# A change to a kernel

A Trainium2 kernel in Tile. Each change is traced through the code before it is run; then its result is given, and at the end why.

## The inputs

From the reference program:

~~~python
D_MODEL = 1024
BATCH = 1
SEQ = 256
DEPTH = 1
HEAD_DIM = 64
N_HEADS = D_MODEL // HEAD_DIM
N_HEADS_SB = N_HEADS // 2
N_HEADS_DIL = N_HEADS - N_HEADS_SB
D_SB = N_HEADS_SB * HEAD_DIM
D_DIL = N_HEADS_DIL * HEAD_DIM
DIL_PATTERNS = ((128, 1), (512, 4), (2048, 16))
BLOCK = 128
N_BUCKETS = 32
MAX_DISTANCE = 2048
N_EXPERTS = 16
N_GROUPS = 4
EXPERTS_PER_GROUP = N_EXPERTS // N_GROUPS
TOP_K = 2
D_FF_EXPERT = 1024
ALPHA = (2.0 * DEPTH) ** 0.25
BETA = (8.0 * DEPTH) ** -0.25
LN_EPS = 1e-5
NEG_INF = -1e30
kernel_name = "hymba_style_sb_dilated_grouped_moe_deepnorm"
_drawn_inputs = setup_inputs
def setup_inputs(seed: int = 0) -> dict:
    key = jax.random.key(seed)
    ks = jax.random.split(key, 20)
    f32 = jnp.float32
    d = D_MODEL
    s_in = d ** -0.5
    nrm = lambda k, shape: jax.random.normal(k, shape, f32)
    x = nrm(ks[0], (BATCH, SEQ, d))
    def qkv_cols(k, width):
        kq, kk, kv = jax.random.split(k, 3)
        return [nrm(kq, (DEPTH, d, width)) * s_in,
                nrm(kk, (DEPTH, d, width)) * s_in,
                nrm(kv, (DEPTH, d, width)) * (s_in * BETA)]
    w_in = jnp.concatenate(qkv_cols(ks[1], D_SB) + qkv_cols(ks[2], D_DIL), axis=-1)
    g_sb = 1.0 + 0.05 * nrm(ks[3], (DEPTH, D_SB))
    g_dil = 1.0 + 0.05 * nrm(ks[4], (DEPTH, D_DIL))
    w_out = nrm(ks[5], (DEPTH, d, d)) * (s_in * BETA)
    ln1_g = 1.0 + 0.05 * nrm(ks[6], (DEPTH, d))
    ln1_b = 0.02 * nrm(ks[7], (DEPTH, d))
    ln2_g = 1.0 + 0.05 * nrm(ks[8], (DEPTH, d))
    ln2_b = 0.02 * nrm(ks[9], (DEPTH, d))
    rel_bias = 0.5 * nrm(ks[10], (N_BUCKETS, N_HEADS_DIL))
    w_router = nrm(ks[11], (d, N_EXPERTS)) * s_in
    b_router = 0.01 * nrm(ks[12], (N_EXPERTS,))
    w_gate = nrm(ks[13], (DEPTH, N_EXPERTS, d, D_FF_EXPERT)) * s_in
    w_up = nrm(ks[14], (DEPTH, N_EXPERTS, d, D_FF_EXPERT)) * (s_in * BETA)
    w_down = nrm(ks[15], (DEPTH, N_EXPERTS, D_FF_EXPERT, d)) * (D_FF_EXPERT ** -0.5 * BETA)
    return {"x": x, "w_in": w_in, "g_sb": g_sb, "g_dil": g_dil, "w_out": w_out,
            "ln1_g": ln1_g, "ln1_b": ln1_b, "ln2_g": ln2_g, "ln2_b": ln2_b,
            "rel_bias": rel_bias, "w_router": w_router, "b_router": b_router,
            "w_gate": w_gate, "w_up": w_up, "w_down": w_down}
def setup_inputs(seed=0):
    import zlib
    import numpy as np
    out = dict(_drawn_inputs(seed))
    spreads = {}
    factors = {'ln2_b': 2.858, 'b_router': 6.426, 'g_sb': 2.72}
    for name, (base, spread) in spreads.items():
        noise = np.random.default_rng([zlib.crc32(name.encode()), seed]).standard_normal(out[name].shape)
        drawn = base * np.exp(spread * noise) if base else spread * noise
        out[name] = __import__('jax').numpy.asarray(drawn.astype(out[name].dtype))
    for name, factor in factors.items():
        out[name] = (out[name] * factor).astype(out[name].dtype)
    return out
~~~

## The kernel

This version passes the check below.

~~~python
import math
from collections import defaultdict
from contextlib import ExitStack
from functools import partial
import numpy as np
import concourse.bass as bass
import concourse.tile as tile
from concourse import bacc, bass_utils, mybir
from concourse.bass import ds
from concourse._compat import with_exitstack
F32 = mybir.dt.float32
I32 = mybir.dt.int32
AF = mybir.ActivationFunctionType
ALU = mybir.AluOpType
AX = mybir.AxisListType
D = 1024
T = 256
NT = T // 128
DH = 64
HG = 8
NP = HG // 2
NB = 32
MAX_DIST = 2048
PATTERNS = ((128, 1), (512, 4), (2048, 16))
E = 16
GRP = 4
EPG = E // GRP
FF = 1024
CAP = 64
ALPHA = 2.0 ** 0.25
LN_EPS = 1e-5
RMS_EPS = 1e-6
NEG = -1e30
C_ID, C_IOTA, C_EPS, C_N = 0, 128, 192, 194
R_EL, R_GW, R_LT, R_N = 0, 64, 80, 208
A_BD, A_MASK, A_REL, A_N = 0, 128, 512, 896
def constants():
    i = np.arange(128)
    c = np.zeros((128, C_N), np.float32)
    c[:, C_ID:C_ID + 128] = np.eye(128)
    c[:, C_IOTA:C_IOTA + CAP] = np.arange(1, CAP + 1)[None, :]
    c[:, C_EPS] = RMS_EPS
    c[:, C_EPS + 1] = LN_EPS
    r = np.zeros((128, R_N), np.float32)
    e = np.arange(EPG)
    r[:, R_EL:R_EL + 64] = np.tile((e[None, :] < e[:, None]).reshape(-1), GRP)[None, :]
    r[:, R_GW:R_GW + E] = np.repeat(np.arange(GRP, 0, -1), EPG)[None, :]
    r[:, R_LT:R_LT + 128] = i[:, None] < i[None, :]
    a = np.zeros((128, A_N), np.float32)
    a[:, A_BD:A_BD + 128] = (i[:, None] // DH == i[None, :] // DH) / DH
    strict = np.where(i[None, :] < i[:, None], 0.0, NEG)
    a[:, A_MASK:A_MASK + 384] = np.concatenate([strict, np.zeros((128, 128)), strict], 1)
    rel = a[:, A_REL:]
    d = 255 - np.arange(384)
    dp = np.maximum(d, 0)
    exact = NB // 2
    large = exact + (np.log(np.maximum(dp, 1).astype(np.float32) / np.float32(exact))
                     / np.float32(math.log(MAX_DIST / exact)) * (NB - exact)).astype(np.int32)
    bucket = np.where(dp < exact, dp, np.minimum(large, NB - 1))
    rel[bucket, np.arange(384)] = 1.0
    n = sum(((d >= 0) & (d <= w) & (d % r_ == 0)).astype(np.int32) for w, r_ in PATTERNS)
    rel[NB] = np.where(n > 0, np.log(np.maximum(n, 1).astype(np.float64)), NEG)
    return c, r, a
EARLY = 18
LATE = 3
ONCE = 2
W_IN, W_OUT = 12, 4
ALONE, PAIRED = 2, 96
FIRST = 8
LATER = 40
CUT = 128
PIECES = ((4, 4, 4, 4, 4), (4, 4, 4, 4, 2))
LAG = 3
BANKS = {"mm": 3, "z": 2, "tr": 1, "om": 2}
SPARE = 6
@with_exitstack
def trunk(ctx: ExitStack, tc: tile.TileContext, x, w_in, g_sb, g_dil, w_out, ln1_g, ln1_b, ln2_g, ln2_b,
          rel_bias, w_router, b_router, w_gate, w_up, w_down, cst_d, rou_d, att_d, out):
    nc = tc.nc
    x, out = x[0], out[0]
    w_in, w_out = w_in[0], w_out[0]
    w_exp = [w_gate[0], w_up[0], w_down[0]]
    def pool(stack, name, bufs=1, **kw):
        return stack.enter_context(tc.tile_pool(name=name, bufs=bufs, reuse_waits="tile", **kw))
    base = pool(ctx, "base")
    dram = pool(ctx, "dram", space=bass.MemoryType.DRAM)
    ps = pool(ctx, "ps", space=bass.MemoryType.PSUM)
    def bank(name):
        return ps.tile([128, 512], F32, name=name, bufs=BANKS[name])
    def follow(i, after, reason):
        tc.add_manual_dep(i.ins, after.ins.name, mybir.DependencyInfo(mybir.DependencyClass.NoSync,
                                                                      mybir.DependencyReason.DATA), reason=reason)
    late = []
    def slot(i):
        p = base if i < EARLY or i == EARLY + LATE else late[0]
        return p.tile([128, 2, D], F32, name=f"s{i}")
    OT, YS = EARLY + LATE, EARLY + LATE + 1
    def load_win(i, col, parts=(4, 4), between={}):
        src = w_in[:, col:col + 512].rearrange("(j p) f -> p j f", j=8)
        halves = [slot(2 * i + h).rearrange("p a b -> p (a b)").rearrange("p (j f) -> p j f", j=4) for h in range(2)]
        j = 0
        for n in parts:
            if j in between:
                between[j]()
            nc.sync.dma_start(halves[j // 4][:, j % 4:j % 4 + n], src[:, j:j + n])
            j += n
        return lambda j: halves[j // 4][:, j % 4]
    def warm(p, a, n, after=None):
        for i in range(n):
            i = nc.tensor.matmul(p[:, 0:128], a, a, start=True, stop=True)
            if after:
                follow(i, after, "in the wait that comes next")
    xs = base.tile([128, NT, D], F32, name="xs")
    cst = base.tile([128, C_N], F32, name="cst")
    def load_x(t, c):
        nc.sync.dma_start(xs[:, t, c * 512:(c + 1) * 512], x[t * 128:(t + 1) * 128, c * 512:(c + 1) * 512])
    load_x(0, 0)
    nc.scalar.dma_start(cst, cst_d)
    nc.scalar.preload_act_table_set("natural_log_exp_and_others")
    c_vs = load_win(0, 1024, (1, 1, 2, 2, 2), {2: lambda: load_x(0, 1)})
    load_x(1, 0)
    load_x(1, 1)
    ident = cst[:, C_ID:C_ID + 128]
    iota = cst[:, C_IOTA:C_IOTA + CAP]
    eps_rms = cst[:, C_EPS:C_EPS + 1]
    eps_ln = cst[:, C_EPS + 1:C_EPS + 2]
    ln_col = base.tile([128, 2, 8], F32, name="ln_col")
    ln1 = base.tile([128, 2, D], F32, name="ln1")
    pos1 = base.tile([128, NT, E], F32, name="pos1")
    gate = base.tile([128, NT, E], F32, name="gate")
    gate_ov = base.tile([128, NT, E], F32, name="gate_ov")
    cnt_i = base.tile([128, E], I32, name="cnt_i")
    most_i = base.tile([128, 1], I32, name="most_i")
    def picked(pair, t):
        pick = late[0].tile([128, 2, CAP], F32, name=f"pick{t}", bufs=1)
        i = nc.vector.tensor_tensor(pick, iota[:, None, :].to_broadcast([128, 2, CAP]),
                                    pos1[:, t, 2 * pair:2 * pair + 2][:, :, None].to_broadcast([128, 2, CAP]),
                                    op=ALU.is_equal)
        if pair:
            follow(i, turned[-1], "the pair before has been gathered")
        return pick.rearrange("p a b -> p (a b)")
    def gather(xp, t):
        pick = picked(0, t)
        for j in range(8):
            nc.tensor.matmul(xp[j // 4][:, j % 4 * 128:(j % 4 + 1) * 128], xs[:, t, j::8], pick,
                             start=t == 0 and j % 4 == 0, stop=t == NT - 1 and j % 4 == 3, skip_group_check=True)
    def turned_back(dst, src, j):
        return nc.vector.tensor_scalar(dst, src, ln_col[:, 0, j:j + 1], ln_col[:, 1, j:j + 1],
                                       op0=ALU.mult, op1=ALU.add)
    turned = []
    def by_model():
        return late[0].tile([128, 8, 128], F32, name="xg", bufs=1)
    def gathered(xp):
        xg = by_model()
        for j in range(8):
            turned.append(turned_back(xg[:, j], xp[j // 4][:, j % 4 * 128:(j % 4 + 1) * 128], j))
        return xg
    seq = [(e, m, j) for e in range(E) for m in range(3) for j in range(8)]
    starts = [*range(0, ALONE, 2), *range(ALONE + 1, PAIRED, 2), *range(PAIRED, len(seq), 2)]
    todo = [seq[n:n + 1 if n == PAIRED - 1 else n + 2] for n in starts]
    todo[-16:] = todo[-12:-4] + [[(e, 2, 2 * q)] for q in range(4) for e in (E - 2, E - 1)]
    order, rest = [], []
    ring = {}
    def source(e, m):
        return w_exp[m][e].rearrange("(p j) f -> p j f", j=8)
    def load_columns(s, e, q):
        s = s.rearrange("p a b -> p (a b)").rearrange("p (j f) -> p j f", j=8)
        src = source(e, 2)[:, :, q * 256:(q + 1) * 256]
        def part(s, src, lo, hi, n):
            for j in range(0, 8, n):
                nc.sync.dma_start(s[:, j:j + n, lo:hi], src[:, j:j + n, lo:hi])
        split = 256 - CUT if q == 3 else 256
        part(s, src, 0, split, PIECES[e - E][q])
        if e == E - 2:
            rest.append((s, src))
        elif split < 256:
            part(*rest[-1], split, 256, PIECES[0][4])
            part(s, src, split, 256, PIECES[1][4])
        return s
    def load(g, i, s=None):
        s = slot(i) if s is None else s
        e, m, j = g[0]
        if e >= E - 2 and m == 2:
            ring[e, j // 2] = load_columns(s, e, j // 2)
            return
        if len(g) == 2 and g[1] == (e, m, j + 1):
            nc.sync.dma_start(s, source(e, m)[:, j:j + 2])
        else:
            for a, (e, m, j) in enumerate(g):
                nc.sync.dma_start(s[:, a], source(e, m)[:, j])
        for a, row in enumerate(g):
            ring[row] = s[:, a], i if a == len(g) - 1 else None
    def load_next(i):
        if todo:
            load(todo.pop(0), i)
        else:
            order.append(i)
    def taken(row, refill=True):
        i = ring.pop(row)[1]
        if refill and i is not None and i < EARLY + LATE:
            load_next(i)
        return i
    def widened(p, row, xg, i):
        w = ring[row][0].rearrange("p (q c r) -> p c q r", c=2, r=4)
        j = row[2]
        for c in range(2):
            nc.tensor.matmul(p[c * CAP:(c + 1) * CAP], xg[:, j, i * CAP:(i + 1) * CAP], w[:, c],
                             start=j == 0, stop=j == 7)
    def ln_rows(dst, g, b):
        for i, v in enumerate((g, b)):
            nc.gpsimd.dma_start(dst[0:1, i], v)
            nc.gpsimd.partition_broadcast(dst[:, i], dst[0:1, i])
    with ExitStack() as mix:
        p_o = pool(mix, "p_o", side="right")
        oT = slot(OT).rearrange("p a b -> p (a b)").rearrange("p (n t) -> p n t", n=2 * NP)
        rou = p_o.tile([128, R_N], F32, name="rou")
        wr = p_o.tile([128, 8, E], F32, name="wr")
        br = p_o.tile([128, E], F32, name="br")
        g_row = p_o.tile([3 * HG, 128], F32, name="g_row")
        gT = p_o.tile([128, 3 * HG], F32, name="gT")
        ones = p_o.tile([128, 128], F32, name="ones")
        nc.vector.memset(ones, 1.0)
        warm(bank("tr"), ones, 6)
        with ExitStack() as att:
            sb = pool(att, "p_x", side="right")
            wk = pool(att, "att", 2)
            xT = sb.tile([128, 8, T], F32, name="xT")
            ac = wk.tile([128, A_N], F32, name="ac", bufs=1)
            nc.sync.dma_start(ac, att_d)
            nc.sync.dma_start(g_row[0:4], g_sb.rearrange("o (t p) -> (o t) p", p=128))
            nc.sync.dma_start(g_row[4:8], g_dil.rearrange("o (t p) -> (o t) p", p=128))
            nc.sync.dma_start(g_row[8:16], ln1_g.rearrange("o (t p) -> (o t) p", p=128))
            nc.sync.dma_start(g_row[16:24], ln1_b.rearrange("o (t p) -> (o t) p", p=128))
            rb = wk.tile([128, HG], F32, name="rb", bufs=1)
            nc.gpsimd.memset(rb, 0.0)
            nc.gpsimd.memset(rb[32:33], 1.0)
            nc.sync.dma_start(rb[0:NB], rel_bias)
            c_qs, c_ks = [load_win(i, c) for i, c in ((1, 0), (2, 512))]
            nc.sync.dma_start(wr, w_router.rearrange("(j p) e -> p j e", p=128))
            nc.sync.dma_start(br, bass.AP(tensor=b_router.tensor, offset=b_router.offset, ap=[[0, 128], [1, E]]))
            nc.sync.dma_start(ln_col[:, 0], ln1_g.rearrange("o (p j) -> (o p) j", j=8))
            nc.sync.dma_start(ln_col[:, 1], ln1_b.rearrange("o (p j) -> (o p) j", j=8))
            nc.sync.dma_start(rou, rou_d)
            ln_rows(ln1, ln1_g, ln1_b)
            nc.vector.tensor_scalar(ln1[:, 1], ln1[:, 1], ALPHA, None, op0=ALU.mult)
            c_vd, c_qd, c_kd = [load_win(i, c) for i, c in ((3, 2560), (4, 1536), (5, 2048))]
            wo = []
            for k in range(W_OUT):
                s = slot(W_IN + k)
                nc.sync.dma_start(s, w_out[k * 256:(k + 1) * 256].rearrange("(k p) d -> p k d", p=128))
                wo.append(s)
            def turn_x(t, j4):
                p = bank("mm")
                for j in range(4):
                    d = (j4 * 4 + j) * 128
                    i = nc.tensor.transpose(p[:, j * 128:(j + 1) * 128], xs[:, t, d:d + 128], ident)
                if t == j4 == 0:
                    warm(bank("tr"), ones, 3, i)
                dst = xT[:, j4 * 4:j4 * 4 + 4, t * 128:(t + 1) * 128]
                nc.any.tensor_copy(dst, p.rearrange("p (j k) -> p j k", j=4))
            turns = {(0, 0): (0, 0), (0, 2): (0, 1), (0, 7): (1, 0), (1, 2): (1, 1)}
            def values(w):
                v = sb.tile([128, NT, 512], F32, name="vv", bufs=2)
                for t in range(NT):
                    p = bank("mm")
                    for j in range(8):
                        if w is c_vs and (t, j) in turns:
                            turn_x(*turns[t, j])
                        nc.tensor.matmul(p, xT[:, j, t * 128:(t + 1) * 128], w(j), start=j == 0, stop=j == 7)
                    nc.any.tensor_copy(v[:, t], p)
                return v
            def keyed(w, i, name, scale, back=False):
                p = bank("mm")
                for j in range(8):
                    nc.tensor.matmul(p[:, 0:T], w(j)[:, i * 128:(i + 1) * 128], xT[:, j], start=j == 0, stop=j == 7)
                r = wk.tile([128, T], F32, name=name)
                if scale:
                    src = p[:, 0:T].rearrange("p (t q) -> p t q", t=NT)
                    nc.scalar.activation(r.rearrange("p (t q) -> p t q", t=NT), src[:, :, ::-1] if back else src,
                                         AF.Copy, scale=DH ** -0.5)
                else:
                    nc.vector.tensor_copy(r, p[:, 0:T])
                return r
            def logits(q, k):
                zs = [bank("z")[:, 0:384] for hh in range(2)]
                for lo, hi, kn in ((0, 128, 128), (128, 384, 256)):
                    for hh in range(2):
                        r = slice(hh * DH, (hh + 1) * DH)
                        t = lo // 128
                        nc.tensor.matmul(zs[hh][:, lo:hi], q[r, t * 128:(t + 1) * 128], k[r, 0:kn],
                                         start=True, stop=True)
                return zs
            def transposed(a, back=False):
                p = bank("tr")[:, 0:384]
                for b in range(3):
                    nc.tensor.transpose(p[:, b * 128:(b + 1) * 128], a[:, b * 128:(b + 1) * 128], ident)
                r = wk.tile([128, 384], F32, name="aT")
                src = p.rearrange("p (b q) -> p b q", b=3)
                i = nc.scalar.copy(r.rearrange("p (b q) -> p b q", b=3), src[:, :, ::-1] if back else src)
                return r, i
            def stick(z):
                zm = wk.tile([128, 384], F32, name="zm")
                nc.vector.tensor_tensor(zm, z, ac[:, A_MASK:A_MASK + 384], op=ALU.add)
                l = wk.tile([128, 384], F32, name="l")
                nc.vector.scalar_tensor_tensor(l, zm, -1.0, zm, op0=ALU.mult, op1=ALU.min)
                nc.scalar.activation(l, l, AF.Exp)
                nc.scalar.activation(l, l, AF.Ln, bias=1.0)
                nc.vector.scalar_tensor_tensor(l, zm, 0.0, l, op0=ALU.max, op1=ALU.add)
                s = wk.tile([128, 384], F32, name="s")
                for lo, hi in ((0, 128), (128, 384)):
                    nc.vector.tensor_tensor_scan(s[:, lo:hi][:, ::-1], l[:, lo:hi][:, ::-1],
                                                 zero.to_broadcast([128, hi - lo]), 0.0, op0=ALU.add, op1=ALU.add)
                nc.vector.tensor_tensor(s, zm, s, op=ALU.subtract)
                nc.scalar.activation(s, s, AF.Exp)
                return transposed(s)
            vec_d = dram.tile([HG, 384], F32, name="vec_d")
            def bias_vector():
                pvec = bank("mm")
                nc.tensor.matmul(pvec[0:HG, 0:384], rb, ac[:, A_REL:A_REL + 384], start=True, stop=True)
                vec = wk.tile([HG, 384], F32, name="vec", bufs=1)
                nc.scalar.copy(vec, pvec[0:HG, 0:384])
                nc.gpsimd.dma_start(vec_d, vec)
                pg = bank("mm")
                nc.tensor.transpose(pg[:, 0:3 * HG], g_row, ident[0:3 * HG, 0:3 * HG])
                nc.vector.tensor_copy(gT, pg[:, 0:3 * HG])
            def bias(h):
                f = wk.tile([128, 256], F32, name="f")
                nc.gpsimd.dma_start(f, bass.AP(tensor=vec_d.tensor, offset=vec_d.offset + h * 384,
                                               ap=[[1, 128], [1, 256]]))
                return f
            def dilated(z, f):
                st = wk.tile([128, 6], F32, name="st")
                l = wk.tile([128, 384], F32, name="l")
                s = wk.tile([128, 384], F32, name="s")
                spans = ((0, 128), (128, 384))
                for t, (lo, hi) in enumerate(spans):
                    nc.vector.tensor_tensor_reduce(l[:, lo:hi], z[:, lo:hi], f[:, 256 - (hi - lo):], 1.0, -3e38,
                                                   ALU.add, ALU.max, st[:, t:t + 1])
                nc.vector.tensor_scalar(st[:, 0:2], st[:, 0:2], -1.0, None, op0=ALU.mult)
                for t, (lo, hi) in enumerate(spans):
                    nc.scalar.activation(s[:, lo:hi], l[:, lo:hi], AF.Exp, bias=st[:, t:t + 1],
                                         accum_out=st[:, 2 + t:3 + t])
                nc.vector.reciprocal(st[:, 4:6], st[:, 2:4])
                for t, (lo, hi) in enumerate(spans):
                    nc.vector.tensor_scalar(s[:, lo:hi], s[:, lo:hi], st[:, 4 + t:5 + t], None, op0=ALU.mult)
                return transposed(s, True)
            zero = wk.tile([128, 1], F32, name="zero", bufs=1)
            nc.gpsimd.memset(zero, 0.0)
            def group(w_q, w_k, w_v, dil):
                v = values(w_v)
                for i in range(NP):
                    if not dil and i == 0:
                        bias_vector()
                    q = keyed(w_q, i, "q", True, dil)
                    k = keyed(w_k, i, "k", False)
                    fs = [bias(2 * i + hh) for hh in range(2)] if dil else None
                    zs = logits(q, k)
                    o = bank("om")
                    heads = [dilated(zs[hh], fs[hh]) if dil else stick(zs[hh]) for hh in range(2)]
                    for n, keys in enumerate((slice(0, 256), slice(256, 384))):
                        for hh, (a, _) in enumerate(heads):
                            c = slice((2 * i + hh) * DH, (2 * i + hh + 1) * DH)
                            mm = nc.tensor.matmul(o[hh * DH:(hh + 1) * DH, n * 128:T], v[:, n, c], a[:, keys],
                                                  start=not n, stop=bool(n))
                            if not hh and not n:
                                follow(mm, heads[1][1], "side by side with the other head's")
                    sq = wk.tile([128, T], F32, name="sq", bufs=1)
                    nc.scalar.activation(sq, o[:, 0:T], AF.Square)
                    m = bank("om")
                    nc.tensor.matmul(m[:, 0:T], ac[:, A_BD:A_BD + 128], sq, start=True, stop=True)
                    rs = wk.tile([128, T], F32, name="rs", bufs=1)
                    nc.scalar.activation(rs, m[:, 0:T], AF.Ln, bias=eps_rms)
                    nc.scalar.activation(rs, rs, AF.Exp, scale=-0.5)
                    n = i + (NP if dil else 0)
                    nc.vector.scalar_tensor_tensor(oT[:, n], o[:, 0:T], gT[:, n:n + 1], rs, op0=ALU.mult, op1=ALU.mult)
            group(c_qs, c_ks, c_vs, False)
            group(c_qd, c_kd, c_vd, True)
        late.append(pool(ctx, "late"))
        first = [todo.pop(FIRST) for _ in range(ONCE)]
        for i in range(W_IN + W_OUT, EARLY):
            load_next(i)
        for i in range(W_IN):
            load_next(i)
        load(first[0], YS)
        for i in range(LATE):
            load_next(EARLY + i)
        wk = pool(mix, "post", 2, side="right")
        load(seq[ALONE:ALONE + 1], None, wk.tile([128, 1, D], F32, name="one", bufs=1))
        wg = wk.tile([128, 8, E], F32, name="wg", bufs=1)
        sums = wk.tile([128, 2, E], F32, name="sums", bufs=1)
        for i, w in enumerate((wg, wr)):
            nc.vector.tensor_tensor(w, wr, gT[:, HG * (i + 1):HG * (i + 2)][:, :, None].to_broadcast([128, 8, E]),
                                    op=ALU.mult)
            nc.vector.tensor_reduce(sums[:, i], w.rearrange("p j e -> p e j"), axis=AX.X, op=ALU.add)
        lp = bank("om")
        nc.tensor.matmul(lp[:, 0:2 * E], ones, sums.rearrange("p a e -> p (a e)"), start=True, stop=True)
        nc.vector.tensor_copy(sums[:, 0], lp[:, 0:E])
        nc.vector.tensor_tensor(sums[:, 1], br, lp[:, E:2 * E], op=ALU.add)
        parts = [[(0, 512), (512, 1024)], [(0, 512), (512, 896), (896, 1024)]]
        pr = [[bank("z" if lo > 512 * (1 - t) else "mm") for lo, hi in parts[t]] for t in range(NT)]
        def project(t, n, ks):
            lo, hi = parts[t][n]
            for k in ks:
                nc.tensor.matmul(pr[t][n][:, 0:hi - lo], oT[:, k, t * 128:(t + 1) * 128],
                                 wo[k // 2][:, k % 2, lo:hi], start=k == 0, stop=k == 7)
        def small(name, *shape):
            return wk.tile([128, *shape], F32, name=name)
        for t in range(NT):
            for n in range(len(parts[t])):
                project(t, n, range(0, 4))
        for i in range(W_OUT // 2):
            load_next(W_IN + i)
        hots = small("hot", NT, E)
        for t in range(NT):
            st = wk.tile([128, 3, 6], F32, name="bst")
            mv = wk.tile([128, 4], F32, name="mv")
            nT = by_model()
            lp = bank("om")
            def land(n):
                s = xs[:, t, slice(*parts[t][n])]
                nc.vector.scalar_tensor_tensor(s, s, ALPHA, pr[t][n][:, 0:parts[t][n][1] - parts[t][n][0]],
                                               op0=ALU.mult, op1=ALU.add)
                nc.vector.bn_stats(st[:, n], s)
            def turn(n, p):
                lo, hi = parts[t][n]
                for j in range(lo, hi, 128):
                    nc.tensor.transpose(p[:, j - lo:j - lo + 128], xs[:, t, j:j + 128], ident)
                nc.scalar.copy(nT[:, lo // 128:hi // 128], p[:, 0:hi - lo].rearrange("p (j c) -> p j c", c=128))
            def route(n):
                for j in range(parts[t][n][0] // 128, parts[t][n][1] // 128):
                    nc.tensor.matmul(lp[:, 0:E], nT[:, j], wg[:, j], start=j == 0, stop=j == 7)
            last = len(parts[t]) - 1
            for n in range(last):
                project(t, n, range(4, 8))
            land(0)
            turn(0, bank("tr"))
            project(t, last, range(4, 8))
            for n in range(1, last + 1):
                land(n)
                turn(n, bank("z" if n < last else "tr"))
            for n in range(last + 1):
                route(n)
            if t == NT - 1:
                load(first[1], OT)
                for i in range(W_OUT // 2, W_OUT):
                    load_next(W_IN + i)
            nc.vector.bn_aggr(mv[:, 0:2], st[:, 0:len(parts[t])].rearrange("p a b -> p (a b)"))
            rs = mv[:, 2:3]
            nc.scalar.activation(rs, mv[:, 1:2], AF.Ln, bias=eps_ln)
            nc.scalar.activation(rs, rs, AF.Exp, scale=-0.5)
            nc.vector.scalar_tensor_tensor(mv[:, 3:4], mv[:, 0:1], -1.0, rs, op0=ALU.mult, op1=ALU.mult)
            z = small("lg", E)
            p = small("p", E)
            st = small("rst", 5)
            nc.vector.scalar_tensor_tensor(z, sums[:, 0], mv[:, 3:4], sums[:, 1], op0=ALU.mult, op1=ALU.add)
            nc.vector.scalar_tensor_tensor(z, lp[:, 0:E], rs, z, op0=ALU.mult, op1=ALU.add)
            nc.vector.tensor_reduce(st[:, 0:1], z, axis=AX.X, op=ALU.max, negate=True)
            last_exp = nc.scalar.activation(p, z, AF.Exp, bias=st[:, 0:1])
            nc.scalar.activation(xs[:, t], xs[:, t], AF.Identity, scale=rs, bias=mv[:, 3:4])
            pe = p.rearrange("p (g e) -> p g e", g=GRP)
            ze = z.rearrange("p (g e) -> p g e", g=GRP)
            other = ze[:, :, None, :].to_broadcast([128, GRP, EPG, EPG])
            own = ze[:, :, :, None].to_broadcast([128, GRP, EPG, EPG])
            cmp = small("cmp", E, 2, EPG)
            ties = cmp[:, :, 1].rearrange("p (g a) b -> p g a b", g=GRP)
            before = rou[:, R_EL:R_EL + 64].rearrange("p (g a b) -> p g a b", g=GRP, a=EPG)
            nc.vector.tensor_tensor(ties, other, own, op=ALU.is_equal)
            nc.vector.tensor_tensor(cmp[:, :, 0].rearrange("p (g a) b -> p g a b", g=GRP), other, own, op=ALU.is_gt)
            nc.vector.tensor_tensor(ties, ties, before, op=ALU.mult)
            rank = small("rank", GRP, EPG)
            nc.vector.tensor_reduce(rank.rearrange("p g e -> p (g e)"), cmp.rearrange("p e a b -> p e (a b)"),
                                    axis=AX.X, op=ALU.add)
            top = small("top", GRP, EPG)
            nc.vector.scalar_tensor_tensor(top, rank, 1.5, pe, op0=ALU.is_lt, op1=ALU.mult)
            two = small("two", E)
            nc.vector.tensor_scalar(two, rank.rearrange("p g e -> p (g e)"), 1.5, None, op0=ALU.is_lt)
            gs = small("gs", 2, GRP)
            nc.vector.tensor_reduce(gs[:, 0], top, axis=AX.X, op=ALU.add)
            nc.vector.tensor_reduce(st[:, 1:2], gs[:, 0], axis=AX.X, op=ALU.max)
            nc.vector.scalar_tensor_tensor(gs[:, 1], gs[:, 0], st[:, 1:2], rou[:, R_GW:R_GW + E:EPG],
                                           op0=ALU.is_ge, op1=ALU.mult)
            nc.vector.tensor_reduce(st[:, 2:3], gs[:, 1], axis=AX.X, op=ALU.max)
            hot = hots[:, t]
            nc.vector.scalar_tensor_tensor(hot, rou[:, R_GW:R_GW + E], st[:, 2:3], two,
                                           op0=ALU.is_equal, op1=ALU.mult)
            pp = bank("om")
            for b in range(t):
                nc.tensor.matmul(pp[:, 0:E], ones, hots[:, b], start=b == 0, stop=False)
            placed = nc.tensor.matmul(pp[:, 0:E], rou[:, R_LT:R_LT + 128], hot, start=t == 0, stop=True)
            nc.vector.scalar_tensor_tensor(pos1[:, t], pp[:, 0:E], 1.0, hot, op0=ALU.add, op1=ALU.mult)
            if t == 0:
                xp = [bank("mm") for j4 in range(2)]
            if t:
                gather(xp, t)
            with tc.high_priority(offset=-LATER):
                if not t:
                    gather(xp, t)
                nc.vector.scalar_tensor_tensor(gate[:, t], p, 1.0, hot, op0=ALU.mult, op1=ALU.mult,
                                               accum_out=st[:, 3:4])
                nc.vector.reciprocal(st[:, 4:5], st[:, 3:4])
                nc.vector.tensor_scalar(gate[:, t], gate[:, t], st[:, 4:5], None, op0=ALU.mult)
                nc.vector.scalar_tensor_tensor(gate_ov[:, t], pos1[:, t], CAP + 0.5, gate[:, t],
                                               op0=ALU.is_gt, op1=ALU.mult)
        xg = gathered(xp)
        with tc.high_priority(offset=-LATER):
            pp = bank("om")
            for t in range(NT):
                i = nc.tensor.matmul(pp[:, 0:E], ones, hots[:, t], start=t == 0, stop=t == NT - 1)
                follow(i, placed, "the places first")
            nc.vector.tensor_copy(cnt_i, pp[:, 0:E])
            mostf = small("mostf", 1)
            nc.vector.tensor_reduce(mostf, pp[:, 0:E], axis=AX.X, op=ALU.max)
            nc.vector.tensor_copy(most_i, mostf)
            warm(bank("z"), ident, 3, placed)
        gate0 = bank("mm")
        for row in seq[:ALONE + 1]:
            widened(gate0, row, xg, 0)
            taken(row)
    wk = pool(ctx, "exp", side="right")
    def table(name, after):
        follow(nc.scalar.preload_act_table_set(name), after, "one function set after another")
    table("silu_and_others", last_exp)
    most = nc.values_load(most_i[0:1, 0:1], min_val=0, max_val=T)
    held, fin = [], []
    acc = ys2 = last_silu = None
    toks = [slice(t * 128, (t + 1) * 128) for t in range(NT)]
    def quarters(v, c):
        return v.rearrange("p (h c f) -> p c h f", h=2, c=2)[:, c]
    def both(p):
        return p.rearrange("p (h f) -> p h f", h=2)
    class Gather:
        def __init__(self, pair):
            self.pair = pair
            self.pick = [None] * NT
            self.xp = [None, None]
            self.xt = [None, None]
            self.xg = None
        def rows(self, c, t):
            if self.pick[t] is None:
                self.pick[t] = picked(self.pair, t)
            if not t:
                self.xp[c] = bank("z")
            nc.tensor.matmul(self.xp[c], self.pick[t], xs[:, t, c * 512:(c + 1) * 512], start=t == 0, stop=t == NT - 1)
            if t == NT - 1:
                nc.scalar.copy(ys2[:, 1, c * 512:(c + 1) * 512], self.xp[c])
        def turn(self, h):
            if not h:
                self.xg = by_model()
            p = bank("z")
            for j in range(4 * h, 4 * h + 4):
                nc.tensor.transpose(p[:, j % 4 * 128:(j % 4 + 1) * 128], ys2[:, 1, j::8], ident)
            for j in range(4 * h, 4 * h + 4):
                turned.append(turned_back(self.xg[:, j], p[:, j % 4 * 128:(j % 4 + 1) * 128], j))
    backs = {}
    def put_back(pair):
        p = bank("z")
        for t in range(NT):
            wp = wk.tile([128, 2, CAP], F32, name=f"wp{t}", bufs=1)
            for i in range(2):
                e = 2 * pair + i
                nc.vector.tensor_scalar(wp[:, i], iota, pos1[:, t, e:e + 1], gate[:, t, e:e + 1],
                                        op0=ALU.is_equal, op1=ALU.mult)
            nc.tensor.transpose(p[:, t * 128:(t + 1) * 128], wp.rearrange("p a b -> p (a b)"), ident)
        backs[pair] = wk.tile([128, T], F32, name="back", bufs=1)
        nc.any.tensor_copy(backs[pair], p[:, 0:T])
    def spread(pair, t, c):
        p = bank("om")
        nc.tensor.matmul(p, backs[pair][:, toks[t]], ys2[:, 0, c * 512:(c + 1) * 512], start=True, stop=True)
        a = acc[:, t, c * 512:(c + 1) * 512]
        nc.vector.tensor_tensor(a, a, p, op=ALU.add)
    def residual():
        nonlocal acc
        acc = slot(OT)
        for t in range(NT):
            nc.vector.scalar_tensor_tensor(acc[:, t], xs[:, t], ALPHA, ln1[:, 0], op0=ALU.mult, op1=ALU.mult)
            nc.gpsimd.tensor_tensor(acc[:, t], acc[:, t], ln1[:, 1], op=ALU.add)
    def settle(t, c):
        if not c:
            fin.append([bank(("om", "z")[t]) for _ in range(2)])
        nc.tensor.matmul(both(fin[t][c]), ident, quarters(acc[:, t], c), start=True, stop=False,
                         skip_group_check=True)
    def expert(e, xg, others):
        nonlocal last_silu, ys2
        i = e % 2
        def other(*place):
            for f in others.pop(place, ()):
                f()
        gu = []
        for m in range(2):
            p = gate0 if e == m == 0 else bank("mm")
            for j in range(ALONE + 1 if e == m == 0 else 0, 8):
                other("gu"[m], j)
                widened(p, (e, m, j), xg, i)
                hold = e == SPARE and m == 0 and j < 6
                s = taken((e, m, j), not hold)
                if hold and s is not None:
                    held.append(s)
            gu.append(p)
        h = wk.tile([128, 512], F32, name="h", bufs=1)
        last_silu = nc.scalar.activation(h, gu[0], AF.Silu)
        other("t", 0)
        p = bank("mm")
        hT = wk.tile([128, 4, 2, CAP], F32, name="hT", bufs=2)
        for rs in (range(0, 2), range(2, 4)):
            a, b = (v.rearrange("p (q r) -> p q r", r=4)[:, :, rs[0]:rs[0] + 2] for v in (h, gu[1]))
            nc.vector.tensor_tensor(a, a, b, op=ALU.mult)
            for r in rs:
                nc.tensor.transpose(p[:, r * 128:(r + 1) * 128], h[:, r::4], ident)
            nc.scalar.copy(hT[:, rs[0]:rs[0] + 2].rearrange("p r c s -> p (r c s)"),
                           p[:, rs[0] * 128:rs[0] * 128 + 256])
        if e < E - 2:
            y = bank("tr")
            for j in range(8):
                other("d", j)
                w = ring[e, 2, j][0]
                for c in range(2):
                    nc.tensor.matmul(y[c * CAP:(c + 1) * CAP], hT[:, j % 4, j // 4], w[:, c * 512:(c + 1) * 512],
                                     start=j == 0, stop=j == 7)
                taken((e, 2, j))
            if e == 0:
                ys2 = slot(YS)
                residual()
            for c in range(2):
                nc.any.tensor_copy(ys2[i * CAP:(i + 1) * CAP, 0, c * 512:(c + 1) * 512], y[c * CAP:(c + 1) * CAP])
        assert not others, others
        return hT
    def pairs(first, end):
        nonlocal xg
        for pair in range(first, end):
            a, b = defaultdict(list), defaultdict(list)
            if pair > first:
                for n, (t, c) in enumerate((t, c) for t in range(NT) for c in range(2)):
                    a["g", 2 + n].append(partial(spread, pair - 1, t, c))
            a["u", 2].append(partial(put_back, pair))
            if pair < E // 2 - 1:
                nxt = Gather(pair + 1)
                if pair:
                    a["t", 0].append(partial(nxt.rows, 0, 0))
                else:
                    b["g", 4].append(partial(nxt.rows, 0, 0))
                b["u", 0].append(partial(nxt.rows, 0, 1))
                b["u", 4].append(partial(nxt.rows, 1, 0))
                b["t", 0].append(partial(nxt.rows, 1, 1))
                b["d", 3].append(partial(nxt.turn, 0))
                b["d", 4].append(partial(nxt.turn, 1))
            else:
                a["t", 0].append(partial(settle, 0, 0))
                b["g", 4].append(partial(settle, 0, 1))
                b["u", 0].append(partial(settle, 1, 0))
                b["t", 0].append(partial(settle, 1, 1))
            hTs = [expert(2 * pair + i, xg, o) for i, o in enumerate((a, b))]
            if pair < E // 2 - 1:
                xg = nxt.xg
        if end < E // 2:
            for t in range(NT):
                for c in range(2):
                    spread(end - 1, t, c)
        return hTs
    with tc.manual_schedule(engines={mybir.EngineType.PE}):
        pairs(0, SPARE // 2 + 1)
    overflow(tc, most, held, slot, bank, xs, ident, turned_back, cnt_i, gate_ov, w_exp, acc)
    for i in held:
        load_next(i)
    with tc.manual_schedule(engines={mybir.EngineType.PE}):
        hTs = pairs(SPARE // 2 + 1, E // 2)
    back = backs[E // 2 - 1]
    ln2, last = slot(order.pop(0)), slot(order.pop(0))
    ln_rows(ln2, ln2_g, ln2_b)
    table("natural_log_exp_and_others", last_silu)
    edges = [0, 256, 512, 768, D - CUT, D]
    chunks = list(zip(edges, edges[1:]))
    st = [wk.tile([128, len(chunks), 6], F32, name="bst", bufs=2) for t in range(NT)]
    def land(n, after):
        lo, hi = chunks[n]
        for t in range(NT):
            p = fin[t][lo // 256 % 2][:, lo // 512 * 256 + lo % 256:][:, 0:hi - lo]
            i = nc.tensor.matmul(p, back[:, toks[t]], last[:, 0, lo:hi], start=False, stop=True,
                                 skip_group_check=True)
            follow(i, after, "the rows are on their way meanwhile")
            nc.vector.bn_stats(st[t][:, n], p)
        return i
    for n, (lo, hi) in enumerate(chunks):
        y = bank("mm")[:, 0:hi - lo]
        for step in range(8 + LAG):
            for c, j in ((0, step), (1, step - LAG)):
                if not 0 <= j < 8:
                    continue
                w = ring[E - 2 + c, lo // 256][:, j, lo % 256:][:, 0:hi - lo]
                i = nc.tensor.matmul(y[c * CAP:(c + 1) * CAP], hTs[c][:, j % 4, j // 4], w, start=j == 0, stop=j == 7)
                if n and step == LAG and c == 0:
                    follow(i, landed, "the rows before land first")
            if n and step == LAG - 1:
                landed = land(n - 1, i)
        nc.scalar.copy(last[:, 0, lo:hi], y)
    land(len(chunks) - 1, i)
    mvs = [wk.tile([128, 4], F32, name="mv", bufs=2) for t in range(NT)]
    for mv, s in zip(mvs, st):
        stats = nc.vector.bn_aggr(mv[:, 0:2], s.rearrange("p a b -> p (a b)"))
        nc.scalar.activation(mv[:, 2:3], mv[:, 1:2], AF.Ln, bias=eps_ln)
        nc.scalar.activation(mv[:, 2:3], mv[:, 2:3], AF.Exp, scale=-0.5)
        nc.vector.scalar_tensor_tensor(mv[:, 3:4], mv[:, 0:1], -1.0, mv[:, 2:3], op0=ALU.mult, op1=ALU.mult)
    for t, c in ((0, 0), (1, 1), (0, 1), (1, 0)):
        s, g, b, o = (quarters(v, c) for v in (acc[:, t], ln2[:, 0], ln2[:, 1], out[toks[t]]))
        f = both(fin[t][c])
        mv = mvs[t]
        if t == c == 1:
            nc.scalar.activation(s, f, AF.Identity, scale=mv[:, 2:3], bias=mv[:, 3:4])
        for h in ((slice(0, 1), slice(1, 2)) if t else (slice(0, 2),)):
            if t == c == 1:
                nc.gpsimd.tensor_tensor(s[:, h], s[:, h], g[:, h], op=ALU.mult)
                nc.gpsimd.tensor_tensor(s[:, h], s[:, h], b[:, h], op=ALU.add)
            else:
                i = nc.vector.scalar_tensor_tensor(s[:, h], f[:, h], mv[:, 0:1], g[:, h],
                                                   op0=ALU.subtract, op1=ALU.mult)
                if t == c == 0:
                    follow(i, stats, "all deviations first")
                nc.vector.scalar_tensor_tensor(s[:, h], s[:, h], mv[:, 2:3], b[:, h], op0=ALU.mult, op1=ALU.add)
            (nc.scalar if t == c == 1 else nc.sync).dma_start(o[:, h], s[:, h])
def overflow(tc, most, slots, slot, bank, xs, ident, turned_back, cnt_i, gate_ov, w_exp, acc):
    nc = tc.nc
    with tc.If(most > CAP):
        xo = slot(slots[0]).rearrange("p a b -> p (a b)").rearrange("p (j t) -> p j t", j=8)
        wgu = slot(slots[1]).rearrange("p a b -> p (a b)").rearrange("p (m j f) -> p m j f", m=2, j=8)
        wd = slot(slots[2])
        for t in range(NT):
            for j in range(8):
                p = bank("z")
                nc.tensor.transpose(p[:, 0:128], xs[:, t, j::8], ident)
                turned_back(xo[:, j, t * 128:(t + 1) * 128], p[:, 0:128], j)
        with tc.For_i(0, E) as e:
            n = nc.values_load(cnt_i[0:1, ds(e, 1)], min_val=0, max_val=T)
            with tc.If(n > CAP):
                py = [[bank("om") for c in range(2)], [bank("tr"), bank("z")]]
                for f in range(8):
                    for m in range(2):
                        src = w_exp[m][ds(e, 1)].rearrange("o (p j) f -> p (o j) f", j=8)
                        nc.gpsimd.dma_start(wgu[:, m], src[:, :, f * 128:(f + 1) * 128])
                    src = w_exp[2][ds(e, 1)].rearrange("o (k p) f -> p (o k) f", p=128)
                    nc.gpsimd.dma_start(wd[:, 0], src[:, f])
                    pgu = []
                    for m in range(2):
                        p = bank("mm")[:, 0:T]
                        for j in range(8):
                            nc.tensor.matmul(p, wgu[:, m, j], xo[:, j], start=j == 0, stop=j == 7)
                        pgu.append(p)
                    hT = wd[:, 1, 0:T]
                    nc.scalar.activation(hT, pgu[0], AF.Silu)
                    nc.vector.tensor_tensor(hT, hT, pgu[1], op=ALU.mult)
                    for t in range(NT):
                        for c in range(2):
                            nc.tensor.matmul(py[t][c], hT[:, t * 128:(t + 1) * 128], wd[:, 0, c * 512:(c + 1) * 512],
                                             start=f == 0, stop=f == 7)
                for t in range(NT):
                    for c in range(2):
                        a = acc[:, t, c * 512:(c + 1) * 512]
                        nc.vector.scalar_tensor_tensor(a, py[t][c], gate_ov[:, t, ds(e, 1)], a,
                                                       op0=ALU.mult, op1=ALU.add)
_INS = ["x", "w_in", "g_sb", "g_dil", "w_out", "ln1_g", "ln1_b", "ln2_g", "ln2_b", "rel_bias", "w_router",
        "b_router", "w_gate", "w_up", "w_down"]
def kernel(**inputs):
    nc = bacc.Bacc("TRN2", target_bir_lowering=False, num_devices=1, dynamic_dma_scratch_size=4096)
    arrays, args = {}, []
    data = [(n, np.ascontiguousarray(inputs[n])) for n in _INS] + list(zip(("cst", "rou", "att"), constants()))
    for name, a in data:
        arrays[f"in_{name}_dram"] = a
        args.append(nc.dram_tensor(f"in_{name}_dram", a.shape, mybir.dt.from_np(a.dtype), kind="ExternalInput").ap())
    args.append(nc.dram_tensor("out_0_dram", (1, T, D), F32, kind="ExternalOutput").ap())
    with tile.TileContext(nc) as tc:
        trunk(tc, *args)
    r = bass_utils.run_bass_kernel_spmd(nc, [arrays], core_ids=[0])
    return r.results[0]["out_0_dram"]
~~~

## The check

Each version is built for the chip and then run in the instruction-level simulator with its race detector on. The run must end, and the outputs must be finite and agree with the reference within bounds. A version can fail by a data race, a semaphore race, a deadlock, NaN or inf, wrong values, a read of memory that it has not written, or a refusal by the build. The simulator fills memory that was never written with NaN and refuses most reads of bytes that still belong to an earlier tile. Tile gives a tile its slot at its first write; tiles of one tag take their slots in the order in which the code first writes them, while other ready work may be reordered; a deadlock over slots is found when the kernel is built.

## Change 1, to the kernel above

~~~diff
--- before.py
+++ after.py
@@ -599,15 +599,15 @@
         h = wk.tile([128, 512], F32, name="h", bufs=1)
         last_silu = nc.scalar.activation(h, gu[0], AF.Silu)
         other("t", 0)
-        p = bank("mm")
         hT = wk.tile([128, 4, 2, CAP], F32, name="hT", bufs=2)
-        for rs in (range(0, 2), range(2, 4)):
+        for rs, p in ((range(0, 2), bank("mm")), (range(2, 4), bank("om"))):
             a, b = (v.rearrange("p (q r) -> p q r", r=4)[:, :, rs[0]:rs[0] + 2] for v in (h, gu[1]))
             nc.vector.tensor_tensor(a, a, b, op=ALU.mult)
             for r in rs:
                 nc.tensor.transpose(p[:, r * 128:(r + 1) * 128], h[:, r::4], ident)
             nc.scalar.copy(hT[:, rs[0]:rs[0] + 2].rearrange("p r c s -> p (r c s)"),
                            p[:, rs[0] * 128:rs[0] * 128 + 256])
+        other("t", 1)
         if e < E - 2:
             y = bank("tr")
             for j in range(8):
@@ -624,45 +624,34 @@
                 nc.any.tensor_copy(ys2[i * CAP:(i + 1) * CAP, 0, c * 512:(c + 1) * 512], y[c * CAP:(c + 1) * CAP])
         assert not others, others
         return hT
-    def pairs(first, end):
+    def general():
+        overflow(tc, most, held, slot, bank, xs, ident, turned_back, cnt_i, gate_ov, w_exp, acc)
+        for i in held:
+            load_next(i)
+    def pairs():
         nonlocal xg
-        for pair in range(first, end):
+        for pair in range(E // 2):
             a, b = defaultdict(list), defaultdict(list)
-            if pair > first:
-                for n, (t, c) in enumerate((t, c) for t in range(NT) for c in range(2)):
-                    a["g", 2 + n].append(partial(spread, pair - 1, t, c))
-            a["u", 2].append(partial(put_back, pair))
+            if pair:
+                a["g", 2] = [partial(spread, pair - 1, t, c) for t in range(NT) for c in range(2)]
             if pair < E // 2 - 1:
                 nxt = Gather(pair + 1)
-                if pair:
-                    a["t", 0].append(partial(nxt.rows, 0, 0))
-                else:
-                    b["g", 4].append(partial(nxt.rows, 0, 0))
-                b["u", 0].append(partial(nxt.rows, 0, 1))
-                b["u", 4].append(partial(nxt.rows, 1, 0))
-                b["t", 0].append(partial(nxt.rows, 1, 1))
-                b["d", 3].append(partial(nxt.turn, 0))
-                b["d", 4].append(partial(nxt.turn, 1))
+                rows = [partial(nxt.rows, c, t) for c in range(2) for t in range(NT)]
+                b["d", 4] = [partial(nxt.turn, h) for h in range(2)]
             else:
-                a["t", 0].append(partial(settle, 0, 0))
-                b["g", 4].append(partial(settle, 0, 1))
-                b["u", 0].append(partial(settle, 1, 0))
-                b["t", 0].append(partial(settle, 1, 1))
+                rows = [partial(settle, t, c) for t in range(NT) for c in range(2)]
+            places = [a["t", 0], a["t", 1], b["t", 0], b["t", 1]]
+            places[0].append(partial(put_back, pair))
+            for place, f in zip(places if pair else [places[2]] * 2 + [places[3]] * 2, rows):
+                place.append(f)
+            if pair == SPARE // 2:
+                b["g", 6].append(general)
             hTs = [expert(2 * pair + i, xg, o) for i, o in enumerate((a, b))]
             if pair < E // 2 - 1:
                 xg = nxt.xg
-        if end < E // 2:
-            for t in range(NT):
-                for c in range(2):
-                    spread(end - 1, t, c)
         return hTs
     with tc.manual_schedule(engines={mybir.EngineType.PE}):
-        pairs(0, SPARE // 2 + 1)
-    overflow(tc, most, held, slot, bank, xs, ident, turned_back, cnt_i, gate_ov, w_exp, acc)
-    for i in held:
-        load_next(i)
-    with tc.manual_schedule(engines={mybir.EngineType.PE}):
-        hTs = pairs(SPARE // 2 + 1, E // 2)
+        hTs = pairs()
     back = backs[E // 2 - 1]
     ln2, last = slot(order.pop(0)), slot(order.pop(0))
     ln_rows(ln2, ln2_g, ln2_b)
@@ -718,7 +707,7 @@
             (nc.scalar if t == c == 1 else nc.sync).dma_start(o[:, h], s[:, h])
 def overflow(tc, most, slots, slot, bank, xs, ident, turned_back, cnt_i, gate_ov, w_exp, acc):
     nc = tc.nc
-    with tc.If(most > CAP):
+    with tc.If(most > CAP, preferred_fallthrough_block=False):
         xo = slot(slots[0]).rearrange("p a b -> p (a b)").rearrange("p (j t) -> p j t", j=8)
         wgu = slot(slots[1]).rearrange("p a b -> p (a b)").rearrange("p (m j f) -> p m j f", m=2, j=8)
         wd = slot(slots[2])
~~~

### Trace

1. The hunks in order.
 - `expert`: the one `p = bank("mm")` for the `hT` transposes becomes two PSUM tiles, `bank("mm")` for r 0 and 1 and `bank("om")` for r 2 and 3. A new place `other("t", 1)` follows the loop.
 - `pairs`: the two calls become one over all eight pairs, with `general` (overflow plus the held refills) run as a filler at `b["g", 6]` of pair 3. `spread` is bunched at `("g", 2)`, `put_back` moves to `a["t", 0]`, the gather rows and the `settle` calls move to the "t" places, and both `turn` calls go to `b["d", 4]`.
 - `overflow`: `tc.If` gains `preferred_fallthrough_block=False`.
 - Tags touched: `mm` (3 banks), `z` (2), `tr` (1), `om` (2).

2. Transpose tile, shapes. For r = 2, 3 the writes are `p[:, r * 128:(r + 1) * 128]`, so columns 256 to 511 of the new `om` tile. The copy reads `rs[0] * 128` = 256 to 511. Every byte read is written first, and 512 fp32 is one 2 KiB bank. Each copy now reads a bank that the other pair of transposes does not write. Nothing in the addressing is wrong.

3. Pair 0. `places` is `[a["t",0], a["t",1], b["t",0], b["t",1]]`; the defaultdict creates empty lists, which `other` pops, so `assert not others` holds. The rows go to b: `rows(0,0)`, `rows(0,1)` at `b["t",0]`, `rows(1,0)`, `rows(1,1)` at `b["t",1]`. `ys2` is made at the end of expert 0, before the first copy into `ys2[:, 1]` in expert 1. Both turns at `b["d", 4]` come after both halves were copied. `by_model` has one buffer; its new tile is written after expert 1's gate and up matmuls, the last readers of the old `xg`. This place closes.

4. A middle pair, 3, experts 6 and 7. At `("g", 2)` of expert 6 the four `spread(2, ...)` tiles pass through two `om` banks; each is read by a VectorE add into `acc` and then released. `put_back(3)` comes later, so `backs[2]` in its single buffer has been read. The `z` demand at `a["t", 0]` is the `put_back` tile and `xp[0]`, two banks; `xp[0]` is finished at `a["t", 1]`, and `xp[1]` opens in b. The expert 6 transposes take an `om` bank, which the ScalarE copy into `hT` releases. No `om` tile outlives its step here.

5. Overflow at `b["g", 6]`. Is a bank missing while expert 7's gate tile is open? That tile holds one `mm` bank; `pgu` takes two, making three of three. `py` takes two `om`, one `tr` and one `z`; at that point spreads, `hT` copies and the expert 6 `y` copies use none for long. The held slots come from expert 6, `m == 0`, `j < 6`: rows 1, 3 and 5 or their like carry the slot index, giving the three slots that `slots[0]` to `slots[2]` need. `acc` already exists. How `tc.If` behaves inside `manual_schedule`, and the new keyword, are left out of the printed lines, so neither decides anything.

6. Last pair, 7, experts 14 and 15. The rows are `settle(0,0)`, `settle(0,1)`, `settle(1,0)`, `settle(1,1)`, laid at `a["t",0]`, `a["t",1]`, `b["t",0]`, `b["t",1]`. `settle` at c = 0 runs `fin.append([bank(("om", "z")[t]) for _ in range(2)])`, so `fin[0]` is two `om` tiles and `fin[1]` two `z` tiles. Their readers are the final `land` calls (`start=False` matmul, `bn_stats`) and the closing `f = both(fin[t][c])` reads. Each holds its bank from its first write until then.

7. `om` count by hand, expert 14. At `("g", 2)` the four `spread(6, ...)` tiles come and go. At `("t", 0)`, `settle(0,0)` writes `fin[0][0]`: one of two banks held. Then the transposes for r = 2, 3 write their `om` tile: two of two, and the copy to `hT` frees it. At `("t", 1)`, `settle(0,1)` writes `fin[0][1]`: two of two, both held to the end. So expert 14 gets through.

8. `om` count, expert 15. `expert` runs the same loop for every e; only the down projection is under `if e < E - 2`. At `("t", 0)`, `settle(1,0)` writes a `z` bank, which does not relieve `om`. Then `(range(2, 4), bank("om"))` needs a third `om` tile, first written by the transpose of `h[:, 2::4]`. Can either of the two be free? `fin[0][0]` is read by `land(0)`, into which goes `last[:, 0, lo:hi]`, copied from `y`, whose c = 1 half multiplies `hTs[1][:, j % 4, j // 4]`. `hTs[1]` at j % 4 = 2 and 3 is what the transposes in question produce. `fin[0][1]` is read by `land` of later chunks, which hang on the same `hTs[1]`.

9. Does some order escape? First writes of one tag follow code order, so the two `fin[0]` tiles come before expert 15's tile; PE is moreover under `manual_schedule`, which fixes its order. The release of a tile waits for all its accessors, and those of `fin[0]` need the blocked transposes. This is a cycle: transpose waits for an `om` bank, the bank waits for `land`, `land` waits for `last`, and `last` waits for the transpose's copy. In the code before the change the transposes lived in `mm`, which `fin` does not hold. A count check for `mm` at that moment: the gate tile is free after the Silu, the up tile and the first-half tile are at most two of three, so `mm` is not where it sticks.

10. Other places, briefly. `z` in pair 7: the `put_back` tile is copied to `backs[7]` and freed before `settle(1,0)` and `settle(1,1)` take both banks; no gather uses `z` after that. The `spread` for pair 7 does not exist, as before, since `land` does that work. `acc` is complete before `settle(0,0)`, because `spread(6, ...)` precedes it in expert 14.

11. Weighing. The PSUM addressing, the gather moves and the overflow bank counts close. The `om` count in expert 15 does not: three tiles are wanted of two banks, and the two holders are released only by work that depends on the third. It does not depend on data or on timing, so the forecast is a slot deadlock, found when the kernel is built.

Verdict before the run: it deadlocks (chance of passing: 3 in 100).

### Result

The version deadlocked.

~~~text
DeadlockException: Deadlock detected!
Tile wp0_2709 (needed by I-2710, InstTensorScalarPtr from kernel.py::561) is waiting for a slot of tag 'wp0' (without tag= or offset=, a tile's tag is its name) of pool 'exp' (bufs=1); all of that tag's slots are held by wp0_2475.
Tile wp1_2713 (needed by I-2714, InstTensorScalarPtr from kernel.py::561) is waiting for a slot of tag 'wp1' (without tag= or offset=, a tile's tag is its name) of pool 'exp' (bufs=1); all of that tag's slots are held by wp1_2479.
Tile mm_2093 (needed by I-2007, BassTileConditionalBlock from kernel.py::710) is waiting for a slot of tag 'mm' (without tag= or offset=, a tile's tag is its name) of pool 'ps' (bufs=3); only 1 of that tag's slots is held (by mm_1988), but this control-flow block can't start until as many are free as its body uses.
Tile s17_2320 (needed by I-2321, InstDMACopy from kernel.py::187) is waiting for a slot of tag 's17' (without tag= or offset=, a tile's tag is its name) of pool 'base' (bufs=1); all of that tag's slots are held by s17_1802.
Tile s0_2327 (needed by I-2328, InstDMACopy from kernel.py::187) is waiting for a slot of tag 's0' (without tag= or offset=, a tile's tag is its name) of pool 'base' (bufs=1); all of that tag's slots are held by s0_1808.
Tile s1_2333 (needed by I-2334, InstDMACopy from kernel.py::187) is waiting for a slot of tag 's1' (without tag= or offset=, a tile's tag is its name) of pool 'base' (bufs=1); all of that tag's slots are held by s1_1832.
Tile s2_2339 (needed by I-2340, InstDMACopy from kernel.py::187) is waiting for a slot of tag 's2' (without tag= or offset=, a tile's tag is its name) of pool 'base' (bufs=1); all of that tag's slots are held by s2_1838.
Tile s3_2345 (needed by I-2346, InstDMACopy from kernel.py::187) is waiting for a slot of tag 's3' (without tag= or offset=, a tile's tag is its name) of pool 'base' (bufs=1); all of that tag's slots are held by s3_1863.
[cut]
~~~

## Trying a fix

The cut message names two things at the root. The block of `tc.If(most > CAP, preferred_fallthrough_block=False)`, I-2007, waits for `mm` banks, and mm_1988 holds one of the three. The block cannot start until as many are free as its body uses. Step 5 counted two, but the `pgu` tiles turn over 16 times, so the body likely claims all three. The change's `b["g", 6].append(general)` puts the block inside expert 7's gate sum: mm_1988 is freed only after the Silu behind the block. The `wp0`, `wp1`, `s17` and `s0` to `s3` lines are consequences. The repair can start the block with no PSUM tile open: `b["g", 0]`, before that gate tile's first write, is such a place. Expert 15's `om` cycle, found in steps 8 and 9, is a second fault; `mm` has the gate bank free after Silu.

~~~diff
--- before.py
+++ after.py
@@ -601,5 +601,5 @@
         other("t", 0)
         hT = wk.tile([128, 4, 2, CAP], F32, name="hT", bufs=2)
-        for rs, p in ((range(0, 2), bank("mm")), (range(2, 4), bank("om"))):
+        for rs, p in ((range(0, 2), bank("mm")), (range(2, 4), bank("mm"))):
             a, b = (v.rearrange("p (q r) -> p q r", r=4)[:, :, rs[0]:rs[0] + 2] for v in (h, gu[1]))
             nc.vector.tensor_tensor(a, a, b, op=ALU.mult)
@@ -646,5 +646,5 @@
                 place.append(f)
             if pair == SPARE // 2:
-                b["g", 6].append(general)
+                b["g", 0].append(general)
             hTs = [expert(2 * pair + i, xg, o) for i, o in enumerate((a, b))]
             if pair < E // 2 - 1:
~~~

At `b["g", 0]` of pair 3 expert 6's tiles and `xp[0]` have only reads ahead of the block, so all eight banks come free, and the three held slots are already gathered. Gate, up and the first transposes fill `mm`; the second transposes take the gate's bank after Silu, also in expert 15. The remaining risk is the unprinted handling of a conditional block inside `manual_schedule`, with the gate tile made before it and written after it. Chance of passing: 82 in 100.

The patched version passed the check.

The run confirms that the two edits together pass the check (the patched version was not run on a chip). It does not prove the `mm` hunk, which no run tested alone. That the body claims all three banks follows from the first message instead: only one of the three was held, and the block still waited. The patch cures the fault. `general` stays a filler and the transposes keep two tiles; given up are the block's place inside the gate sum and the second tile's `om` bank. "are consequences" is likely, not shown.

## Why change 1 failed

The rule comes from the message: the block "can't start until as many are free as its body uses". A block is scheduled as one unit, so its whole demand on a tag must be free at its start, where none of the tiles of that tag that it uses was written before it. PE is under `manual_schedule`, so the gate's matmuls of j = 6 and 7 stand behind the block. Before the change `overflow` stood between two `manual_schedule` regions, after expert 7, with no `mm` tile open.

On a chip. The build stops while the instructions are being ordered, so no program exists and nothing reaches a chip.

The trace in hindsight. The outcome was reached by another cause. Step 8 decided it: a third `om` tile in expert 15 while `fin[0]` holds two. By the code that cycle is real, but it lies behind the block; no printed line of the cut message names it, and no run shows it alone. The patched version lacks it, since both transpose tiles come from `mm`.

Step 5 is false in "`pgu` takes two, making three of three". The body makes 16 such tiles, and by the message two free banks were not enough, so it wants all three. Its "neither decides anything" is false for the `tc.If`: the block's slot demand decides. Step 11 is false in "the overflow bank counts close".

To carry over. When a conditional block is moved into a hand-ordered PE stream, count for each tag the slots its whole body uses, not the tiles live at once, beside any tile open across it whose release waits for work ordered behind it.
